# A change to a kernel

A Trainium2 kernel in Tile for eight cores. Each change is traced through the code before it is run; then its result is given, and at the end why.

## The inputs

From the reference program:

~~~python
D_MODEL = 1024
BATCH = 1
SEQ = 256
DEPTH = 2
N_BRANCHES = 4
BRANCH_WIDTH = D_MODEL // N_BRANCHES
MOBA_HEADS = 4
MOBA_HEAD_DIM = BRANCH_WIDTH // MOBA_HEADS
MOBA_BLOCK = 256
MOBA_TOPK = 3
Q_BLOCK = 128
CONV_WIDTH = 3
POOL_WINDOWS = (2, 4, 8, 16)
POOL_GROUP = BRANCH_WIDTH // len(POOL_WINDOWS)
DIFF_HEADS = 4
DIFF_V_DIM = BRANCH_WIDTH // DIFF_HEADS
DIFF_QK_DIM = DIFF_V_DIM // 2
REL_BUCKETS = 32
REL_MAX_DIST = 128
N_ATTN_HEADS = MOBA_HEADS + DIFF_HEADS
N_MIX_SLICES = 10
W_IN_WIDTH = N_MIX_SLICES * BRANCH_WIDTH + N_BRANCHES * D_MODEL
D_FF_DENSE = 2816
N_EXPERTS = 8
TOP_K_EXPERTS = 2
D_FF_EXPERT = 3584
N_DENSE = (DEPTH + 1) // 2
N_MOE = DEPTH // 2
RMS_EPS = 1e-6
SUBLN_EPS = 1e-5
NEG_INF = -1e30
kernel_name = "hybrid_moba_conv_pool_diffattn_moe"
_drawn_inputs = setup_float32
def setup_float32(seed: int = 0) -> dict:
    key = jax.random.key(0)
    ks = jax.random.split(key, 20)
    def nrm(k, shape, scale):
        return jax.random.normal(k, shape, jnp.float32) * scale
    return {
        "x": nrm(ks[0], (BATCH, SEQ, D_MODEL), 1.0),
        "bias_table": nrm(ks[1], (REL_BUCKETS, N_ATTN_HEADS), 0.5),
        "mix_norm_g": 1.0 + nrm(ks[2], (DEPTH, D_MODEL), 0.05),
        "w_in": nrm(ks[3], (DEPTH, D_MODEL, W_IN_WIDTH), D_MODEL ** -0.5),
        "conv_w": nrm(ks[4], (DEPTH, CONV_WIDTH, BRANCH_WIDTH), CONV_WIDTH ** -0.5),
        "pool_w": nrm(ks[5], (DEPTH, len(POOL_WINDOWS), POOL_GROUP, POOL_GROUP), POOL_GROUP ** -0.5),
        "pool_scale": 1.0 + nrm(ks[6], (DEPTH, BRANCH_WIDTH), 0.1),
        "diff_lambda": nrm(ks[7], (DEPTH, 4, DIFF_QK_DIM), 0.1),
        "diff_subln_g": 1.0 + nrm(ks[8], (DEPTH, DIFF_V_DIM), 0.05),
        "branch_proj": nrm(ks[9], (DEPTH, N_BRANCHES, BRANCH_WIDTH, D_MODEL), BRANCH_WIDTH ** -0.5),
        "w_out": nrm(ks[10], (DEPTH, D_MODEL, D_MODEL), D_MODEL ** -0.5),
        "ffn_norm_g": 1.0 + nrm(ks[11], (DEPTH, D_MODEL), 0.05),
        "dense_w1": nrm(ks[12], (N_DENSE, D_MODEL, D_FF_DENSE), D_MODEL ** -0.5),
        "dense_w3": nrm(ks[13], (N_DENSE, D_MODEL, D_FF_DENSE), D_MODEL ** -0.5),
        "dense_w2": nrm(ks[14], (N_DENSE, D_FF_DENSE, D_MODEL), D_FF_DENSE ** -0.5),
        "moe_router": nrm(ks[15], (N_MOE, D_MODEL, N_EXPERTS), D_MODEL ** -0.5),
        "moe_w1": nrm(ks[16], (N_MOE, N_EXPERTS, D_MODEL, D_FF_EXPERT), D_MODEL ** -0.5),
        "moe_w3": nrm(ks[17], (N_MOE, N_EXPERTS, D_MODEL, D_FF_EXPERT), D_MODEL ** -0.5),
        "moe_w2": nrm(ks[18], (N_MOE, N_EXPERTS, D_FF_EXPERT, D_MODEL), D_FF_EXPERT ** -0.5),
        "final_norm_g": 1.0 + nrm(ks[19], (D_MODEL,), 0.05),
    }
def setup_float32(seed=0):
    import zlib
    import numpy as np
    out = dict(_drawn_inputs(seed))
    spreads = {}
    factors = {}
    for name, (base, spread) in spreads.items():
        noise = np.random.default_rng([zlib.crc32(name.encode()), seed]).standard_normal(out[name].shape)
        drawn = base * np.exp(spread * noise) if base else spread * noise
        out[name] = __import__('jax').numpy.asarray(drawn.astype(out[name].dtype))
    for name, factor in factors.items():
        out[name] = (out[name] * factor).astype(out[name].dtype)
    return out
def setup_inputs():
    return {k: jnp.asarray(v).astype(jnp.bfloat16) for k, v in setup_float32(0).items()}
~~~

## The kernel

This version passes the check below. Parts that the changes do not touch are left out, as marked.

~~~python
import math
import numpy as np
import concourse.bass as bass
from concourse import mybir
AX = ("core_a", "core_b", "hbm")
BF = mybir.dt.bfloat16
HF = mybir.dt.float16
F32 = mybir.dt.float32
FR = mybir.dt.float32r
ACT = mybir.ActivationFunctionType
ALU = mybir.AluOpType
X = mybir.AxisListType.X
RG = [list(range(8))]
NT = 256
CAP = 104
EPS = 1e-6
SUBLN_EPS = 1e-5
NEG = -1e30
def input_shard_spec():
    return {
        "bias_table": (None, AX),
        "conv_w": (None, None, AX),
# ... lines 23 to 36 left out
def _bucket(d):
    n = np.maximum(d, 0)
    nf = np.maximum(n, 16).astype(np.float32)
    large = 16 + (np.log(nf / np.float32(16)) / np.float32(math.log(8.0)) * np.float32(16)).astype(np.int32)
    large = np.minimum(large, 31)
    return np.where(n < 16, n, large)
def _tables():
# ... lines 44 to 55 left out
    cst = np.zeros((8, 128, 16), np.float32)
    li = [0.8 - 0.6 * math.exp(-0.3 * l) for l in range(2)]
    for c in range(8):
# ... lines 59 to 66 left out
        cst[c, :, 4] = c
        cst[c, :, 5] = isd * (1 - li[0])
        cst[c, :, 6] = isd * (1 - li[1])
        cst[c, :, 7] = 1 - isd
        cst[c, :, 8:10] = -0.5 * isd
    a = np.arange(128)
    c128 = np.zeros((128, 3, 128), np.float32)
# ... lines 74 to 77 left out
    iota = np.broadcast_to(np.arange(1, 153, dtype=np.float32), (128, 152)).copy()
    return oh, pm, cst, c128, iota, li
def kernel(tc, ins, outs):
    import ml_dtypes
    nc = tc.nc
    V, S, T, G, SY = nc.vector, nc.scalar, nc.tensor, nc.gpsimd, nc.sync
# ... lines 84 to 92 left out
    KB = 1024
    W0 = 112 * KB
    with tc.sbuf_pool(name="wp", bufs=1) as wp, tc.sbuf_pool(name="cp", bufs=1) as cp, \
            tc.sbuf_pool(name="gp", bufs=3) as gp, tc.sbuf_pool(name="ap", bufs=1) as ap, \
            tc.sbuf_pool(name="mo", bufs=1) as mo, tc.psum_pool(name="pp", bufs=8) as pp:
        cnt = [0]
        def ps(shape, dtype=F32):
            cnt[0] += 1
            n = 1
            for q in shape[1:]:
                n *= q
            t = pp.tile([128, 2048 // mybir.dt.size(dtype)], dtype, tag="ps", name=f"ps{cnt[0]}")
            v = t[0:shape[0], 0:n]
            if len(shape) == 3:
                v = v.rearrange("p (a b) -> p a b", a=shape[1])
            return v
        def tmp(shape, dtype, tag, pool=None):
            cnt[0] += 1
            return (pool or ap).tile(shape, dtype, tag=tag, name=f"{tag}_{cnt[0]}")
        places = {}
        tops = {"early": 88 * KB, "mix": 88 * KB, "ffn": 88 * KB, "moe": 88 * KB}
        def region(phase):
            def alloc(shape, dtype, tag):
                n = mybir.dt.size(dtype)
                for q in shape[1:]:
                    n *= q
                n = (n + 31) // 32 * 32
                key = (phase, tag)
                if key not in places:
                    places[key] = tops[phase]
                    tops[phase] += n
                    assert tops[phase] <= 112 * KB, (phase, tag, tops)
                cnt[0] += 1
                return wp.tile(shape, dtype, name=f"{tag}_{cnt[0]}", offset=places[key])
            return alloc
        early, mix, ffn, moe = (region(p) for p in ("early", "mix", "ffn", "moe"))
        def after(dma, inst):
            tc.add_manual_dep(dma.ins, inst.ins.name, mybir.DependencyInfo(mybir.DependencyClass.Sync, mybir.DependencyReason.DATA), reason="pace")
        xin = early([128, 2, 1024], BF, "xin")
        xv = ins["x"][0].rearrange("(i p) d -> p i d", p=128)
        for i in range(2):
            SY.dma_start(out=xin[:, i, :], in_=xv[:, i, :])
        c128 = cp.tile([128, 3, 128], BF, name="c128")
        S.dma_start(out=c128[:], in_=c128_d[:, :].rearrange("p (a b) -> p a b", a=3))
        ident, tri, flipm = (c128[:, j, :] for j in range(3))
        prm = early([32, 128], BF, "prm")
        V.memset(prm[:], 0.0)
        S.dma_start(out=prm[0:8, :], in_=ins["mix_norm_g"][0].rearrange("(k p) -> k p", p=128))
        ohs = early([33, 512], BF, "ohs")
        G.dma_start(out=ohs[:], in_=oh_d[:, :])
        tcol = early([33, 1], BF, "tcol")
        V.memset(tcol[32:33, :], NEG)
        G.dma_start(out=tcol[0:32, :], in_=ins["bias_table"][:, :])
        prm2 = early([32, 128], BF, "prm2")
        V.memset(prm2[:], 0.0)
        G.dma_start(out=prm2[1:3, :], in_=ins["ffn_norm_g"][:, :])
        G.dma_start(out=prm2[3:4, :], in_=ins["final_norm_g"][:].rearrange("(a p) -> a p", a=1))
        G.dma_start(out=prm2[4:10, 64:96], in_=ins["conv_w"][:, :, :].rearrange("l i c -> (l i) c"))
        G.dma_start(out=prm2[10:12, 96:128], in_=ins["pool_scale"][:, :])
        G.dma_start(out=prm2[12:14, 0:64], in_=ins["diff_subln_g"][:, :])
        dl = early([128, 2, 4, 32], BF, "dl")
        G.dma_start(out=dl[:], in_=ins["diff_lambda"][:, :, :].rearrange("l a d -> (l a d)").partition_broadcast(128))
        identh = cp.tile([128, 128], HF, name="identh")
        G.tensor_copy(identh[:], ident)
        iota = cp.tile([128, 152], HF, name="iota")
        rt_b = cp.tile([128, 8], BF, name="rt_b")
        onesb = cp.tile([128, 128], BF, name="onesb")
        V.memset(onesb[:], 1.0)
        onesr = cp.tile([128, 128], FR, name="onesr")
        V.tensor_copy(onesr[:], onesb[:])
        mhalf = cp.tile([128, 2], F32, name="mhalf")
        V.memset(mhalf[:], -0.5)
        warm = cp.tile([128, 1], F32, name="warm")
        S.activation(warm[:], mhalf[:, 0:1], ACT.Exp)
        W = {}
        def w_tile(name, shape, off):
            W[name] = wp.tile(shape, BF, name=name, offset=off)
            return W[name]
        gate_on = [None]
        def ld(out, in_):
            d = SY.dma_start(out=out, in_=in_)
            if gate_on[0] is not None:
                after(d, gate_on[0])
        def mix_tiles(l, off):
            for nm, shape, n in (("wqk", [128, 8, 128], 2048), ("wvp", [128, 8, 128], 2048), ("wcv", [128, 8, 96], 1536),
                                 ("wg", [128, 4, 8, 128], 8192), ("pj", [128, 8, 128], 2048), ("wo", [128, 8, 128], 2048), ("pw", [128, 32], 64)):
                w_tile(f"{nm}{l}", shape, off)
                off += n
            return off
        def load_qkv(l):
            w = ins["w_in"][l].rearrange("(k p) n -> p k n", p=128)
            base = (pid % 4) * 64 + (pid // 4) * 1792
            for j in range(3):
                ld(W[f"wqk{l}"][:, :, 64 * j:64 * j + 64] if j < 2 else W[f"wvp{l}"][:, :, 0:64], w[:, :, bass.ds(base + 256 * j, 64)])
            ld(W[f"wvp{l}"][:, :, 64:128], w[:, :, bass.ds((pid // 2) * 64 + 1536, 64)])
        def load_cv(l):
            w = ins["w_in"][l].rearrange("(k p) n -> p k n", p=128)
            for j in range(3):
                ld(W[f"wcv{l}"][:, :, 32 * j:32 * j + 32], w[:, :, bass.ds(pid * 32 + 768 + 256 * j, 32)])
            ld(W[f"pw{l}"][0:64, :], ins["pool_w"][l, 0])
        def load_g(l, bs):
            w = ins["w_in"][l].rearrange("(k p) n -> p k n", p=128)
            for b in bs:
                ld(W[f"wg{l}"][:, b, :, :], w[:, :, bass.ds(pid * 128 + 2560 + 1024 * b, 128)])
        def load_po(l):
            bp, pj = ins["branch_proj"][l], W[f"pj{l}"]
            for b, p0, h0, nr, nh in ((0, 0, 0, 4, 4), (3, 64, 0, 4, 4), (1, 0, 4, 8, 2), (2, 0, 6, 8, 2)):
                ld(pj[p0:p0 + 16 * nr, h0:h0 + nh, :], bp[b].rearrange("(q h) n -> q h n", h=nh))
            ld(W[f"wo{l}"][:], ins["w_out"][l].rearrange("(p k) n -> p k n", p=128))
        off = mix_tiles(0, W0)
        for nm, shape, n in (("d1", [128, 8, 352], 5632), ("d3", [128, 8, 352], 5632), ("d2", [128, 3, 1024], 6144)):
            w_tile(nm, shape, off)
            off += n
        mix_tiles(1, off)
        cst = cp.tile([128, 16], F32, name="cst")
        xo_b = early([128, 2, 128], BF, "xo_b")
        PM = wp.tile([128, 2, 256], BF, name="PM", offset=W0 + 55 * KB)
        def first_small():
            SY.dma_start(out=cst[:], in_=cst_d[bass.ds(pid, 1), :, :].rearrange("a p n -> (a p) n"))
            SY.dma_start(out=PM[:], in_=pm_d[bass.ds(pid, 1), :, :].rearrange("a p (i t) -> (a p) i t", i=2))
            SY.dma_start(out=prm2[0:1, :], in_=ins["mix_norm_g"][1:2, bass.ds(pid * 128, 128)])
            SY.dma_start(out=xo_b[:], in_=xv[:, :, bass.ds(pid * 128, 128)])
        load_qkv(0)
        first_small()
# ... lines 217 to 227 left out
        def half(which, q, h):
            lst, src, o = ((mw1, s1, 0), (mw2, s2, W0), (mw3, s3, 56 * KB))[which - 1]
            if lst[q] is None:
                shape = [128, 4, 1024] if which == 2 else [128, 8, 512]
                lst[q] = wp.tile(shape, BF, name=f"mw{which}_{q}", offset=o + 8 * KB * q)
            if which == 2:
                ld(lst[q][:, 2 * h:2 * h + 2, :], src[:, 4 * q + 2 * h:4 * q + 2 * h + 2, :])
            else:
                ld(lst[q][:, 4 * h:4 * h + 4, :], src[:, 4 * h:4 * h + 4, 512 * q:512 * q + 512])
        order = [(w, q, h) for q in range(7) for w in (1, 3) for h in range(2)] + [(2, q, h) for q in range(7) for h in range(2)]
        def moe_next(n):
            for _ in range(n):
                half(*order.pop(0))
        def at(inst):
            gate_on[0] = inst
        def warm_pe(src, n):
            pd = ps([128, 256])
            for _ in range(n):
                T.matmul(pd, lhsT=identh[:], rhs=src, start=True, stop=True)
        ss = cp.tile([128, 2], F32, name="ss0")
        junk = early([128, 1024], BF, "junk")
        for i in range(2):
            S.activation(junk[:], xin[:, i, :], ACT.Square, scale=1.0 / 32, accum_out=ss[:, i:i + 1])
        px = [ps([128, 512], BF).rearrange("p (k t) -> p k t", k=2) for _ in range(4)]
        for i in range(2):
            for k in range(8):
                T.transpose(px[k // 2][:, k % 2, 128 * i:128 * i + 128], xin[:, i, 128 * k:128 * k + 128], ident)
        pt = ps([128, 8], BF)
        T.transpose(pt, prm[0:8, :], ident[0:8, 0:8])
        g0 = cp.tile([128, 8], F32, name="g0")
        V.tensor_copy(g0[:], pt)
        pb = ps([1, 512])
        T.matmul(pb, lhsT=tcol[:], rhs=ohs[:], start=True, stop=True)
        brow = early([1, 512], BF, "brow")
        V.tensor_copy(brow[:], pb)
        BT = wp.tile([128, 2, 256], BF, name="BT", offset=W0 + 54 * KB)
        bw = brow[0:1, :]
        for i in (1, 0):
            n = 128 * (i + 1)
            S.dma_start(out=BT[:, i, 0:n], in_=bass.AP(tensor=bw.tensor, offset=bw.offset + 128 - 128 * i, ap=[list(bw.ap[0]), [1, 128], [1, n]]))
        rtok = tmp([128, 2], F32, "rtok")
        V.tensor_scalar(ss[:], ss[:], EPS, None, op0=ALU.add)
        G.tensor_tensor(rtok[:], ss[:], mhalf[:], op=ALU.pow)
        XG = tmp([128, 8, 256], HF, "gath", gp)
        for k in range(8):
            if k in (2, 4, 7):
                S.activation(XG[:, k, :], px[k // 2][:, k % 2, :], ACT.Copy, scale=g0[:, k:k + 1])
            else:
                V.tensor_scalar(XG[:, k, :], px[k // 2][:, k % 2, :], g0[:, k:k + 1], None, op0=ALU.mult)
        def bcast(rtok):
            dg = tmp([128, 2, 128], FR, "dg")
            pR = ps([128, 256])
            for i in range(2):
                V.tensor_scalar(dg[:, i, :], ident, rtok[:, i:i + 1], None, op0=ALU.mult)
                T.matmul(pR[:, 128 * i:128 * i + 128], lhsT=onesr[:], rhs=dg[:, i, :], start=True, stop=True)
            R = tmp([128, 256], F32, "R")
            S.copy(out=R[:], in_=pR)
            return R
        GM1, GF0, GF1, GFIN, CW, PSC, SLN = 0, 1, 2, 3, 4, 10, 12
        par = cp.tile([128, 32], F32, name="par")
        rt = cp.tile([128, 8], F32, name="rt")
        cdg = cp.tile([128, 2, 3, 32], HF, name="cdg")
        gsub = cp.tile([128, 2], F32, name="gsub")
        ls = cp.tile([128, 4], F32, name="ls")
        le = cp.tile([128, 4], F32, name="le")
        neglam = cp.tile([128, 2], F32, name="neglam")
        lamv = cp.tile([128, 2, 2], F32, name="lamv")
        V.memset(lamv[:], 1.0)
        xT = cp.tile([128, 256], F32, name="xT")
        xgo = cp.tile([128, 256], F32, name="xgo")
        gh = cp.tile([128, 4], F32, name="gh")
        lp = early([128, 4, 32], F32, "lp")
        G.tensor_tensor(lp[:].rearrange("p (l a) d -> p l a d", l=2), dl[:, :, 0::2, :], dl[:, :, 1::2, :], op=ALU.mult)
        def params():
            pt = ps([128, 32], BF)
            T.transpose(pt, prm2[:], ident[0:32, 0:32])
            V.tensor_copy(par[:], pt)
            V.tensor_reduce(ls[:], lp[:], axis=X, op=ALU.add)
            S.activation(le[:], ls[:], ACT.Exp)
            for l in range(2):
                V.tensor_tensor(neglam[:, l:l + 1], le[:, 2 * l + 1:2 * l + 2], le[:, 2 * l:2 * l + 1], op=ALU.subtract)
                V.tensor_scalar(lamv[:, l, 1:2], neglam[:, l:l + 1], -lam_init[l], cst[:, 2:3], op0=ALU.add, op1=ALU.mult)
            for j in range(6):
                G.tensor_scalar(cdg[64:96, j // 3, j % 3, :], identh[64:96, 64:96], par[64:96, CW + j:CW + j + 1], None, op0=ALU.mult)
        def params2():
            for l in range(2):
                V.tensor_scalar(gsub[:, l:l + 1], par[:, SLN + l:SLN + l + 1], cst[:, 5 + l:6 + l], cst[:, 7:8], op0=ALU.mult, op1=ALU.add)
            V.tensor_scalar(gh[:], par[:, 0:4], 0.5, None, op0=ALU.mult)
            px = ps([128, 256], BF)
            for i in range(2):
                T.transpose(px[:, 128 * i:128 * i + 128], xo_b[:, i, :], ident)
            S.copy(out=xT[:], in_=px)
            G.tensor_scalar(xgo[:], xT[:], par[:, GF0:GF0 + 1], None, op0=ALU.mult)
            G.tensor_copy(rt[:], rt_b[:])
        def gather(src, pat="R p f -> S p R f", **kw):
            dst = tmp([128, 8, 256], HF, "gath", gp)
            how = "rearrange" if "p S f" in pat.split("->")[0] else "repeat"
            with tc.collective(replica_groups=RG, shared_outs=[dst[:]], sems=1) as cc:
                inc = cc.remote_dma_broadcast_einops(dst[:], src, remote_sem=cc.sems[0], **{how: pat}, **kw)
                cc.wait_inc(cc.sems[0], inc, acquire=[dst[:]])
            return dst
        def residual(psrc):
            V.scalar_tensor_tensor(xT[:], in0=psrc, scalar=0.5, in1=xT[:], op0=ALU.mult, op1=ALU.add)
        def scaled(out, psrc, gcol):
            return V.scalar_tensor_tensor(out, in0=psrc, scalar=gh[:, gcol:gcol + 1], in1=xgo[:], op0=ALU.mult, op1=ALU.add)
        def prescale(gcol):
            V.tensor_scalar(xgo[:], xT[:], par[:, gcol:gcol + 1], None, op0=ALU.mult)
        def norm_hop(psrc, gcol, gnext):
            xg = tmp([128, 256], HF, "xg")
            scaled(xg[:], psrc, gcol)
            residual(psrc)
            sq = tmp([128, 256], BF, "sq")
            S.activation(sq[:], xT[:], ACT.Square, scale=1.0 / 32)
            pr = ps([128, 2])
            for i in range(2):
                T.matmul(pr[:, i:i + 1], lhsT=sq[:, 128 * i:128 * i + 128], rhs=onesb[:, 0:1], start=True, stop=True)
            warm_pe(xg[:], 10)
            row = tmp([128, 2], F32, "row")
            gC = V.tensor_scalar(row[:], pr, EPS / 8, None, op0=ALU.add)
            at(gC)
            if gcol == GF0:
                load_g(1, (1, 2, 3))
                load_po(1)
                moe_next(2)
            else:
                moe_next(8)
            xgT = tmp([128, 8, 256], HF, "gath", gp)
            rows = tmp([128, 8, 2], F32, "rows")
            with tc.collective(replica_groups=RG, shared_outs=[xgT[:], rows[:]], sems=2) as cc:
# ... lines 357 to 359 left out
                cc.wait_inc(cc.sems[1], i2, acquire=[rows[:]])
            prescale(gnext)
            rsum = tmp([128, 2], F32, "rsum")
            V.tensor_reduce(rsum[:], rows[:].rearrange("p r f -> p f r"), axis=X, op=ALU.add)
            rtok = tmp([128, 2], F32, "rtok")
            G.tensor_tensor(rtok[:], rsum[:], mhalf[:], op=ALU.pow)
            return xgT, rtok
        def mixer(l, XG, R, rtok):
# ... lines 368 to 372 left out
            if R is None:
                R = bcast(rtok)
# ... lines 375 to 377 left out
            Q = mix([64, 2, 256], HF, "Q")
            K = mix([64, 256], HF, "K")
            V.tensor_tensor(K[:], pq[64:128], R[64:128, :], op=ALU.mult)
            for m in range(2):
                V.scalar_tensor_tensor(Q[:, m, :], in0=pq[0:64], scalar=cst[0:64, m:m + 1], in1=R[0:64, :], op0=ALU.mult, op1=ALU.mult)
            sc = [ps([128, 2, 128]), ps([128, 2, 256])]
            for i in (1, 0):
                for m in range(2):
                    T.matmul(sc[i][:, m, :], lhsT=flipm, rhs=BT[:, i, 0:128 * (i + 1)], start=True, stop=False)
                    T.matmul(sc[i][:, m, :], lhsT=Q[:, m, 128 * i:128 * i + 128], rhs=K[:, 0:128 * (i + 1)], start=False, stop=True)
            if l == 0:
                params()
            nm = [mix([128, 2], F32, f"nm{i}") for i in range(2)]
            sm = [mix([128, 2], F32, f"sm{i}") for i in range(2)]
            E = [mix([128, 2, 128], HF, "E0"), mix([128, 2, 256], HF, "E1")]
            for i in (1, 0):
                V.tensor_reduce(nm[i][:], sc[i], axis=X, op=ALU.max, negate=True)
                for m in range(2):
                    S.activation(E[i][:, m, :], sc[i][:, m, :], ACT.Exp, bias=nm[i][:, m:m + 1], accum_out=sm[i][:, m:m + 1])
            pv = ps([128, 2, 128])
            for i in range(2):
                for k in range(8):
                    T.matmul(pv[:, i, :], lhsT=XG[:, k, 128 * i:128 * i + 128], rhs=wvp[:, k, :], start=k == 0, stop=k == 7)
            cv = mix([96, 3, 256], F32, "cv")
            u = mix([96, 258], HF, "u")
            G.memset(u[64:96, 0:2], 0.0)
            for j in (2, 0, 1):
                V.tensor_tensor(cv[64:96, j, :], pc[32 * j:32 * j + 32], R[32 * j:32 * j + 32, :], op=ALU.mult)
            VP = mix([128, 2, 128], HF, "VP")
            G.tensor_tensor(u[64:96, 2:258], cv[64:96, 2, :], cv[64:96, 0, :], op=ALU.mult)
            th = mix([128, 4, 256], HF, "th")
            def gates(h):
                pg = ps([128, 2, 256])
                for b in range(2):
                    for k in range(8):
                        T.matmul(pg[:, b, :], lhsT=wg[:, 2 * h + b, k, :], rhs=XG[:, k, :], start=k == 0, stop=k == 7)
                return pg
            def gate_act(h, pg):
                z = mix([128, 2, 256], F32, f"z{h}")
                for b in range(2):
                    V.tensor_tensor(z[:, b, :], pg[:, b, :], R[:], op=ALU.mult)
                S.activation(th[:, 2 * h:2 * h + 2, :], z[:], ACT.Tanh, scale=0.5)
            pg0 = gates(0)
            if l == 0:
                params2()
            rs = [mix([128, 2], F32, f"rs{i}") for i in range(2)]
            dm = [mix([128, 2, 128], HF, f"dm{i}") for i in range(2)]
            pa = [ps([128, 128]), ps([128, 2, 128])]
            AT = [mix([128, 128], HF, "AT0"), mix([128, 2, 128], HF, "AT1")]
            for i in (1, 0):
                V.reciprocal(rs[i][:], sm[i][:])
                V.tensor_tensor(rs[i][:], rs[i][:], lamv[:, l, :], op=ALU.mult)
                for m in range(2):
                    V.tensor_scalar(dm[i][:, m, :], identh[:], rs[i][:, m:m + 1], None, op0=ALU.mult)
                V.tensor_scalar(VP[:, 1 - i, :], pv[:, 1 - i, :], rtok[:, 1 - i:2 - i], None, op0=ALU.mult)
            for i in (1, 0):
                for kt in range(i + 1):
                    for m in range(2):
                        T.matmul(pa[1][:, kt, :] if i else pa[0], lhsT=E[i][:, m, 128 * kt:128 * kt + 128], rhs=dm[i][:, m, :], start=m == 0, stop=m == 1)
                if i:
                    S.copy(out=AT[1][:], in_=pa[1])
                else:
                    V.tensor_copy(AT[0][:], pa[0])
            po = ps([128, 2, 64])
            T.matmul(po[:, 1, :], lhsT=AT[1][:, 0, :], rhs=VP[:, 0, 0:64], start=True, stop=False)
            T.matmul(po[:, 1, :], lhsT=AT[1][:, 1, :], rhs=VP[:, 1, 0:64], start=False, stop=True)
            T.matmul(po[:, 0, :], lhsT=AT[0][:], rhs=VP[:, 0, 0:64], start=True, stop=True)
            warm_pe(AT[1][:].rearrange("p a b -> p (a b)"), 10)
            so = mix([128, 2], F32, "so")
            jk = mix([128, 64], BF, "jk")
            for i in (1, 0):
                S.activation(jk[:], po[:, i, :], ACT.Square, scale=0.125, accum_out=so[:, i:i + 1])
            V.tensor_scalar(so[:], so[:], SUBLN_EPS, None, op0=ALU.add)
            rr = mix([128, 2], F32, "rr")
            G.tensor_tensor(rr[:], so[:], cst[:, 8:10], op=ALU.pow)
            on = mix([128, 2, 64], HF, "on")
            V.tensor_copy(on[:], po)
            pl = ps([64, 256])
            for i in range(2):
                T.matmul(pl, lhsT=VP[:, i, 64:128], rhs=PM[:, i, :], start=i == 0, stop=i == 1)
            plb = mix([64, 256], HF, "plb")
            S.copy(out=plb[:], in_=pl)
            pcv = ps([128, 256])
            for j in range(3):
                T.matmul(pcv[64:96], lhsT=cdg[64:96, l, j, :], rhs=u[64:96, j:j + 256], start=j == 0, stop=j == 2, tile_position=(64, 64))
            V.tensor_tensor(mine[64:96, :], pcv[64:96], cv[64:96, 1, :], op=ALU.mult)
            py = ps([128, 256])
            T.matmul(py[96:128], lhsT=pw[0:64, :], rhs=plb[:], start=True, stop=True, tile_position=(0, 96))
            S.activation(mine[96:128, :], py[96:128], ACT.Copy, scale=par[96:128, PSC + l:PSC + l + 1])
            dn = mix([128, 2, 128], HF, "dn")
            pn = ps([64, 256])
            for i in range(2):
                V.tensor_scalar(dn[:, i, :], identh[:], rr[:, i:i + 1], None, op0=ALU.mult)
                T.matmul(pn[:, 128 * i:128 * i + 128], lhsT=on[:, i, :], rhs=dn[:, i, :], start=True, stop=True)
            gA = V.tensor_scalar(mine[0:64, :], pn, gsub[0:64, l:l + 1], None, op0=ALU.mult)
            at(gA)
            if l == 0:
                ld(W["d2"][:, 0:2, :], ins["dense_w2"][0, 0:256].rearrange("(k p) n -> p k n", p=128))
                ld(W["d2"][0:96, 2, :], ins["dense_w2"][0, 256:352])
                load_qkv(1)
            else:
                moe_next(2)
            Y = tmp([128, 8, 256], HF, "gath", gp)
            parts = ((64, 96, 4, 6, 2), (96, 128, 6, 8, 2), (0, 64, 0, 4, 4))
            with tc.collective(replica_groups=RG, shared_outs=[Y[:]], sems=3) as cc:
                incs = [cc.remote_dma_broadcast_einops(Y[:, h0:h1, :], mine[p0:p1, :], remote_sem=sem, repeat="R (p h) f -> S (R p) h f", sizes={"h": nh})
                        for sem, (p0, p1, h0, h1, nh) in zip(cc.sems, parts)]
                for sem, inc, (_, _, h0, h1, _) in zip(cc.sems, incs, parts):
                    cc.wait_inc(sem, inc, acquire=[Y[:, h0:h1, :]])
            pg1 = gates(1)
            gate_act(0, pg0)
            gate_act(1, pg1)
            pps = [ps([128, 2, 256]) for _ in range(2)]
            for b, (p0, p1, hs) in enumerate(((0, 64, range(4)), (0, 128, (4, 5)), (0, 128, (6, 7)), (64, 128, range(4)))):
                for h in hs:
                    T.matmul(pps[b // 2][:, b % 2, :], lhsT=pj[p0:p1, h, :], rhs=Y[p0:p1, h, :], start=h == hs[0], stop=h == hs[-1], tile_position=(p0, 0))
            mm = mix([128, 4, 256], HF, "mm")
            for h in range(2):
                V.scalar_tensor_tensor(mm[:, 2 * h:2 * h + 2, :], in0=th[:, 2 * h:2 * h + 2, :], scalar=1.0, in1=pps[h], op0=ALU.add, op1=ALU.mult)
            m2 = mix([128, 2, 256], HF, "m2")
            V.tensor_tensor(m2[:], mm[:, 0:2, :], mm[:, 2:4, :], op=ALU.add)
            mg = tmp([128, 256], HF, "mg")
            gB = V.tensor_tensor(mg[:], m2[:, 0, :], m2[:, 1, :], op=ALU.add)
            at(gB)
            if l == 0:
                load_cv(1)
                load_g(1, (0,))
            else:
                moe_next(2)
            warm_pe(mg[:], 13)
            MG = gather(mg[:], pat="R (p h) f -> S (R p) h f", sizes={"h": 8})
            pw_ = ps([128, 256])
            for k in range(8):
                T.matmul(pw_, lhsT=wo[:, k, :], rhs=MG[:, k, :], start=k == 0, stop=k == 7)
            return pw_
        def scatter_evac(parts, snd, add=False):
            for h in range(4):
                d = snd[:, 2 * h:2 * h + 2, :]
                if add:
                    r = V.tensor_tensor(d, parts[h], d, op=ALU.add)
                elif h % 2:
                    r = V.tensor_copy(d, parts[h])
                else:
                    r = S.copy(out=d, in_=parts[h])
            return r
        def reduce_hop(snd):
            RV = gather(snd[:], pat="R p S f -> S p R f")
            pr = ps([128, 256])
            for k in range(8):
                T.matmul(pr, lhsT=identh[:], rhs=RV[:, k, :], start=k == 0, stop=k == 7)
            return pr
        XG, rtok = norm_hop(mixer(0, XG, None, rtok), GF0, GM1)
        gT = ffn([128, 3, 256], HF, "gT")
        R = None
        for j in range(3):
            M = 128 if j < 2 else 96
            pa = ps([128, 2, 256])
            for w, d in enumerate(("d1", "d3")):
                for k in range(8):
                    T.matmul(pa[0:M, w, :], lhsT=W[d][:, k, 128 * j:128 * j + M], rhs=XG[:, k, :], start=k == 0, stop=k == 7)
                if R is None:
                    R = bcast(rtok)
            z = ffn([128, 2, 256], F32, f"z{j}")
            for w in range(2):
                V.tensor_tensor(z[0:M, w, :], pa[0:M, w, :], R[0:M, :], op=ALU.mult)
            t = ffn([128, 256], F32, f"tf{j}")
            S.activation(t[0:M, :], z[0:M, 0, :], ACT.Tanh, scale=0.5)
            V.scalar_tensor_tensor(t[0:M, :], in0=t[0:M, :], scalar=1.0, in1=z[0:M, 0, :], op0=ALU.add, op1=ALU.mult)
            V.tensor_tensor(gT[0:M, j, :], t[0:M, :], z[0:M, 1, :], op=ALU.mult)
        parts = []
        for h in range(4):
            po = ps([128, 2, 256])
            for e in range(2):
                m = 2 * h + e
                for j in range(3):
                    M = 128 if j < 2 else 96
                    T.matmul(po[:, e, :], lhsT=W["d2"][0:M, j, 128 * m:128 * m + 128], rhs=gT[0:M, j, :], start=j == 0, stop=j == 2)
            parts.append(po)
        snd = tmp([128, 8, 256], HF, "gath", gp)
        at(scatter_evac(parts, snd))
        moe_next(1)
        warm_pe(snd[:, 7, :], 18)
        XG, rtok = norm_hop(reduce_hop(snd), GM1, GF1)
        pr = mixer(1, XG, None, rtok)
        xg = moe([128, 256], F32, "xgf")
        residual(pr)
        scaled(xg[:], pr, GF1)
        sqf = moe([128, 256], BF, "sqf")
        S.activation(sqf[:], xT[:], ACT.Square, scale=1.0 / 32)
        xgb = tmp([128, 256], HF, "xg")
        V.tensor_copy(xgb[:], xg[:])
        prescale(GFIN)
        pt = ps([128, 256], HF)
        pl = ps([128, 2, 16])
        for i in range(2):
            T.matmul(pl[:, i, 0:8], lhsT=xg[:, 128 * i:128 * i + 128], rhs=rt[:], start=True, stop=True)
            T.matmul(pl[:, i, 8:9], lhsT=sqf[:, 128 * i:128 * i + 128], rhs=onesb[:, 0:1], start=True, stop=True)
        for i in range(2):
            T.transpose(pt[:, 128 * i:128 * i + 128], xgb[:, 128 * i:128 * i + 128], identh[:])
        lg = tmp([128, 2, 9], F32, "lg")
        V.tensor_copy(lg[:], pl[:, :, 0:9])
        tm = tmp([128, 256], HF, "xg")
        at(S.copy(out=tm[:], in_=pt))
        moe_next(len(order))
        XT = tmp([128, 8, 256], HF, "gath", gp)
        LG = cp.tile([128, 8, 18], F32, name="LG")
        with tc.collective(replica_groups=RG, shared_outs=[XT[:], LG[:]], sems=2) as cc:
            i2 = cc.remote_dma_broadcast_einops(LG[:], lg[:].rearrange("p a b -> p (a b)"), remote_sem=cc.sems[1], repeat="R p f -> S p R f")
# ... lines 586 to 588 left out
        lgs = cp.tile([128, 2, 9], F32, name="lgs")
        V.tensor_reduce(lgs[:].rearrange("p a b -> p (a b)"), LG[:].rearrange("p r f -> p f r"), axis=X, op=ALU.add)
        rm = cp.tile([128, 2], F32, name="rm")
        V.tensor_scalar(rm[:], lgs[:, :, 8], EPS, None, op0=ALU.add)
        G.tensor_tensor(rm[:], rm[:], mhalf[:], op=ALU.pow)
        m8 = cp.tile([128, 2, 8], F32, name="m8")
        ix = cp.tile([128, 2, 8], mybir.dt.uint32, name="ix")
# ... lines 596 to 598 left out
        eq = cp.tile([128, 2, 2], F32, name="eq")
        V.tensor_scalar(eq[:], ix[:, :, 0:2], cst[:, 4:5], None, op0=ALU.is_equal)
        mask = cp.tile([128, 2], F32, name="mask")
        V.tensor_reduce(mask[:], eq[:], axis=X, op=ALU.add)
        maskb = cp.tile([128, 2], BF, name="maskb")
        V.tensor_copy(maskb[:], mask[:])
# ... lines 605 to 610 left out
        pos = cp.tile([128, 2], F32, name="pos")
        V.tensor_tensor(pos[:], ppos[:, 0:2], mask[:], op=ALU.mult)
        ntok = cp.tile([1, 1], mybir.dt.int32, name="ntok")
        def sel_tile(c0, n, scal, tag):
            t = tmp([128, 2, n], HF, tag)
            p = pos
            if c0:
                p = tmp([128, 2], F32, tag + "p")
                V.tensor_scalar(p[:], pos[:], -float(c0), None, op0=ALU.add)
            for i in range(2):
                V.tensor_scalar(t[:, i, :], iota[:, 0:n], p[:, i:i + 1], scal[:, i:i + 1], op0=ALU.is_equal, op1=ALU.mult)
            return t
        sel0 = sel_tile(0, CAP, rm, "sel")
        V.tensor_copy(ntok[:], ppos[0:1, 2:3])
        dd = cp.tile([128, 2], F32, name="dd")
        V.tensor_tensor(dd[:], m8[:, :, 1], m8[:, :, 0], op=ALU.subtract)
        V.tensor_tensor(dd[:], dd[:], rm[:], op=ALU.mult)
        ee = cp.tile([128, 2], F32, name="ee")
        S.activation(ee[:], dd[:], ACT.Exp)
        w12 = cp.tile([128, 2, 2], F32, name="w12")
# ... lines 631 to 634 left out
        gate = cp.tile([128, 2], F32, name="gate")
        V.tensor_reduce(gate[:], eq[:], axis=X, op=ALU.add)
        def expert_pass(c0, C, sel):
            nf = 512 // C
            HG = mo.tile([128, 8, C], HF, name=f"HG{c0}", offset=8512)
# ... lines 640 to 659 left out
            GT = mo.tile([128, 28, C], HF, name=f"GT{c0}", offset=0)
            groups = [(f, min(nf, 28 - f)) for f in range(0, 28, nf)]
            for gi, (f0, n) in enumerate(groups):
# ... lines 663 to 668 left out
                t = mo.tile([128, nf, C], HF, name=f"mt{c0}_{gi}", offset=10944)
# ... lines 670 to 673 left out
            for ci, (a, M) in enumerate(chunks):
                Ysb = mo.tile([128, 1024], HF, name=f"Ysb{c0}_{ci}", offset=8512) if ci == 0 else tmp([24, 1024], HF, "Ysb1")
# ... lines 676 to 684 left out
            for h in range(4):
                po = ps([128, 2, 256])
                for e in range(2):
                    m = 2 * h + e
                    for ci, (a, M) in enumerate(chunks):
                        T.matmul(po[:, e, :], lhsT=Ys[ci][0:M, 128 * m:128 * m + 128], rhs=selT[ci][0:M, :], start=ci == 0, stop=ci == len(chunks) - 1)
                parts.append(po)
            return parts
        snd = tmp([128, 8, 256], HF, "gath", gp)
        scatter_evac(expert_pass(0, CAP, sel0), snd)
        nreg = nc.values_load(ntok[0:1, 0:1], min_val=0, max_val=256)
        with tc.If(nreg > CAP):
            scatter_evac(expert_pass(CAP, 256 - CAP, sel_tile(CAP, 256 - CAP, rm, "selo")), snd, add=True)
        pr = reduce_hop(snd)
        xgb = tmp([128, 256], HF, "xg")
        residual(pr)
        scaled(xgb[:], pr, GFIN)
        sqf = tmp([128, 256], BF, "sq")
        S.activation(sqf[:], xT[:], ACT.Square, scale=1.0 / 32)
        pt = ps([128, 256], HF)
        pl = ps([128, 2])
        for i in range(2):
            T.transpose(pt[:, 128 * i:128 * i + 128], xgb[:, 128 * i:128 * i + 128], identh[:])
        for i in range(2):
            T.matmul(pl[:, i:i + 1], lhsT=sqf[:, 128 * i:128 * i + 128], rhs=onesb[:, 0:1], start=True, stop=True)
        tm = tmp([128, 256], HF, "xg")
        S.copy(out=tm[:], in_=pt)
        lg = tmp([128, 2], F32, "lgf")
        V.tensor_scalar(lg[:], pl, EPS / 8, None, op0=ALU.add)
        XT2 = tmp([128, 8, 256], HF, "gath", gp)
        LG2 = cp.tile([128, 8, 2], F32, name="LG2")
# ... lines 716 to 720 left out
        l2 = cp.tile([128, 2], F32, name="l2")
        V.tensor_reduce(l2[:], LG2[:].rearrange("p r f -> p f r"), axis=X, op=ALU.add)
        rf = cp.tile([128, 2], F32, name="rf")
        G.tensor_tensor(rf[:], l2[:], mhalf[:], op=ALU.pow)
        fin = mo.tile([128, 2, 8, 128], BF, name="fin", offset=0)
        x2v = XT2[:].rearrange("p r (i d) -> p i r d", i=2)
        V.tensor_scalar(fin[:, 0], x2v[:, 0], rf[:, 0:1], None, op0=ALU.mult)
        V.tensor_scalar(fin[:, 1], x2v[:, 1], rf[:, 1:2], None, op0=ALU.mult)
        for i in range(2):
            (SY if i else S).dma_start(out=out[0, 128 * i:128 * i + 128, :], in_=fin[:, i].rearrange("p r d -> p (r d)"))
~~~

## The check

Each version is built for the chip and then run in the instruction-level simulator with its race detector on. The run must end, and the outputs must be finite and agree with the reference within bounds. A version can fail by a data race, a semaphore race, a deadlock, NaN or inf, wrong values, a read of memory that it has not written, or a refusal by the build. The simulator fills memory that was never written with NaN and refuses most reads of bytes that still belong to an earlier tile. Tile gives a tile its slot at its first write; tiles of one tag take their slots in the order in which the code first writes them, while other ready work may be reordered; a deadlock over slots is found when the kernel is built.

## Change 1, to the kernel above

~~~diff
--- before.py
+++ after.py
@@ -244,6 +244,8 @@
             pd = ps([128, 256])
             for _ in range(n):
                 T.matmul(pd, lhsT=identh[:], rhs=src, start=True, stop=True)
+        order_guard = tc.manual_schedule(engines={mybir.EngineType.PE, mybir.EngineType.DVE, mybir.EngineType.Activation})
+        order_guard.__enter__()
         ss = cp.tile([128, 2], F32, name="ss0")
         junk = early([128, 1024], BF, "junk")
         for i in range(2):
@@ -264,7 +266,7 @@
         bw = brow[0:1, :]
         for i in (1, 0):
             n = 128 * (i + 1)
-            S.dma_start(out=BT[:, i, 0:n], in_=bass.AP(tensor=bw.tensor, offset=bw.offset + 128 - 128 * i, ap=[list(bw.ap[0]), [1, 128], [1, n]]))
+            G.dma_start(out=BT[:, i, 0:n], in_=bass.AP(tensor=bw.tensor, offset=bw.offset + 128 - 128 * i, ap=[list(bw.ap[0]), [1, 128], [1, n]]))
         rtok = tmp([128, 2], F32, "rtok")
         V.tensor_scalar(ss[:], ss[:], EPS, None, op0=ALU.add)
         G.tensor_tensor(rtok[:], ss[:], mhalf[:], op=ALU.pow)
@@ -307,11 +309,11 @@
             for l in range(2):
                 V.tensor_tensor(neglam[:, l:l + 1], le[:, 2 * l + 1:2 * l + 2], le[:, 2 * l:2 * l + 1], op=ALU.subtract)
                 V.tensor_scalar(lamv[:, l, 1:2], neglam[:, l:l + 1], -lam_init[l], cst[:, 2:3], op0=ALU.add, op1=ALU.mult)
+            for l in range(2):
+                V.tensor_scalar(gsub[:, l:l + 1], par[:, SLN + l:SLN + l + 1], cst[:, 5 + l:6 + l], cst[:, 7:8], op0=ALU.mult, op1=ALU.add)
             for j in range(6):
                 G.tensor_scalar(cdg[64:96, j // 3, j % 3, :], identh[64:96, 64:96], par[64:96, CW + j:CW + j + 1], None, op0=ALU.mult)
         def params2():
-            for l in range(2):
-                V.tensor_scalar(gsub[:, l:l + 1], par[:, SLN + l:SLN + l + 1], cst[:, 5 + l:6 + l], cst[:, 7:8], op0=ALU.mult, op1=ALU.add)
             V.tensor_scalar(gh[:], par[:, 0:4], 0.5, None, op0=ALU.mult)
             px = ps([128, 256], BF)
             for i in range(2):
@@ -385,8 +387,6 @@
                 for m in range(2):
                     T.matmul(sc[i][:, m, :], lhsT=flipm, rhs=BT[:, i, 0:128 * (i + 1)], start=True, stop=False)
                     T.matmul(sc[i][:, m, :], lhsT=Q[:, m, 128 * i:128 * i + 128], rhs=K[:, 0:128 * (i + 1)], start=False, stop=True)
-            if l == 0:
-                params()
             nm = [mix([128, 2], F32, f"nm{i}") for i in range(2)]
             sm = [mix([128, 2], F32, f"sm{i}") for i in range(2)]
             E = [mix([128, 2, 128], HF, "E0"), mix([128, 2, 256], HF, "E1")]
@@ -394,6 +394,8 @@
                 V.tensor_reduce(nm[i][:], sc[i], axis=X, op=ALU.max, negate=True)
                 for m in range(2):
                     S.activation(E[i][:, m, :], sc[i][:, m, :], ACT.Exp, bias=nm[i][:, m:m + 1], accum_out=sm[i][:, m:m + 1])
+            if l == 0:
+                params()
             pv = ps([128, 2, 128])
             for i in range(2):
                 for k in range(8):
@@ -418,8 +420,6 @@
                     V.tensor_tensor(z[:, b, :], pg[:, b, :], R[:], op=ALU.mult)
                 S.activation(th[:, 2 * h:2 * h + 2, :], z[:], ACT.Tanh, scale=0.5)
             pg0 = gates(0)
-            if l == 0:
-                params2()
             rs = [mix([128, 2], F32, f"rs{i}") for i in range(2)]
             dm = [mix([128, 2, 128], HF, f"dm{i}") for i in range(2)]
             pa = [ps([128, 128]), ps([128, 2, 128])]
@@ -439,31 +439,31 @@
                 else:
                     V.tensor_copy(AT[0][:], pa[0])
             po = ps([128, 2, 64])
+            pl = ps([64, 256])
+            for i in range(2):
+                T.matmul(pl, lhsT=VP[:, i, 64:128], rhs=PM[:, i, :], start=i == 0, stop=i == 1)
             T.matmul(po[:, 1, :], lhsT=AT[1][:, 0, :], rhs=VP[:, 0, 0:64], start=True, stop=False)
             T.matmul(po[:, 1, :], lhsT=AT[1][:, 1, :], rhs=VP[:, 1, 0:64], start=False, stop=True)
             T.matmul(po[:, 0, :], lhsT=AT[0][:], rhs=VP[:, 0, 0:64], start=True, stop=True)
-            warm_pe(AT[1][:].rearrange("p a b -> p (a b)"), 10)
-            so = mix([128, 2], F32, "so")
-            jk = mix([128, 64], BF, "jk")
-            for i in (1, 0):
-                S.activation(jk[:], po[:, i, :], ACT.Square, scale=0.125, accum_out=so[:, i:i + 1])
-            V.tensor_scalar(so[:], so[:], SUBLN_EPS, None, op0=ALU.add)
-            rr = mix([128, 2], F32, "rr")
-            G.tensor_tensor(rr[:], so[:], cst[:, 8:10], op=ALU.pow)
-            on = mix([128, 2, 64], HF, "on")
-            V.tensor_copy(on[:], po)
-            pl = ps([64, 256])
-            for i in range(2):
-                T.matmul(pl, lhsT=VP[:, i, 64:128], rhs=PM[:, i, :], start=i == 0, stop=i == 1)
             plb = mix([64, 256], HF, "plb")
             S.copy(out=plb[:], in_=pl)
             pcv = ps([128, 256])
             for j in range(3):
                 T.matmul(pcv[64:96], lhsT=cdg[64:96, l, j, :], rhs=u[64:96, j:j + 256], start=j == 0, stop=j == 2, tile_position=(64, 64))
+            so = mix([128, 2], F32, "so")
+            jk = mix([128, 64], BF, "jk")
+            for i in (1, 0):
+                S.activation(jk[:], po[:, i, :], ACT.Square, scale=0.125, accum_out=so[:, i:i + 1])
+            on = mix([128, 2, 64], HF, "on")
+            V.tensor_copy(on[:], po)
             V.tensor_tensor(mine[64:96, :], pcv[64:96], cv[64:96, 1, :], op=ALU.mult)
+            V.tensor_scalar(so[:], so[:], SUBLN_EPS, None, op0=ALU.add)
+            rr = mix([128, 2], F32, "rr")
+            G.tensor_tensor(rr[:], so[:], cst[:, 8:10], op=ALU.pow)
             py = ps([128, 256])
             T.matmul(py[96:128], lhsT=pw[0:64, :], rhs=plb[:], start=True, stop=True, tile_position=(0, 96))
             S.activation(mine[96:128, :], py[96:128], ACT.Copy, scale=par[96:128, PSC + l:PSC + l + 1])
+            warm_pe(AT[1][:].rearrange("p a b -> p (a b)"), 10)
             dn = mix([128, 2, 128], HF, "dn")
             pn = ps([64, 256])
             for i in range(2):
@@ -484,6 +484,8 @@
                         for sem, (p0, p1, h0, h1, nh) in zip(cc.sems, parts)]
                 for sem, inc, (_, _, h0, h1, _) in zip(cc.sems, incs, parts):
                     cc.wait_inc(sem, inc, acquire=[Y[:, h0:h1, :]])
+            if l == 0:
+                params2()
             pg1 = gates(1)
             gate_act(0, pg0)
             gate_act(1, pg1)
@@ -566,7 +568,6 @@
         S.activation(sqf[:], xT[:], ACT.Square, scale=1.0 / 32)
         xgb = tmp([128, 256], HF, "xg")
         V.tensor_copy(xgb[:], xg[:])
-        prescale(GFIN)
         pt = ps([128, 256], HF)
         pl = ps([128, 2, 16])
         for i in range(2):
@@ -576,6 +577,7 @@
             T.transpose(pt[:, 128 * i:128 * i + 128], xgb[:, 128 * i:128 * i + 128], identh[:])
         lg = tmp([128, 2, 9], F32, "lg")
         V.tensor_copy(lg[:], pl[:, :, 0:9])
+        prescale(GFIN)
         tm = tmp([128, 256], HF, "xg")
         at(S.copy(out=tm[:], in_=pt))
         moe_next(len(order))
@@ -728,3 +730,4 @@
         V.tensor_scalar(fin[:, 1], x2v[:, 1], rf[:, 1:2], None, op0=ALU.mult)
         for i in range(2):
             (SY if i else S).dma_start(out=out[0, 128 * i:128 * i + 128, :], in_=fin[:, i].rearrange("p r d -> p (r d)"))
+        order_guard.__exit__(None, None, None)
~~~

### Trace

1. Hunks, in order.
 - `tc.manual_schedule(engines={PE, DVE, Activation})` opens before `ss0` and closes after the output DMAs.
 - The two `BT` loads move from `S.dma_start` to `G.dma_start`.
 - The `gsub` writes move from `params2` into `params`.
 - `params()` moves below the Exp activations, past `nm`, `sm`, `E`.
 - `params2()` moves from after `gates(0)` to after the `Y` collective. It reads `xo_b` and `par`, and writes `gh`, `xT`, `xgo`, `rt`.
 - `pl`, `plb`, `pcv` move up; `so`, `jk`, `on`, `rr` and the warm matmuls move down (tag `ps`, phase `mix`).
 - `prescale(GFIN)` moves below the `lg` copy.

2. `BT` on GpSimd: source `brow` and destination `BT` are both BF, so no cast is involved. The Trainium skill's DMA page lets GpSimd issue plain DMAs as software descriptors; the access pattern is unchanged. `V.tensor_copy(brow[:], pb)` writes the source first, and the score matmuls read `BT` as a tracked tile. Legal and ordered.

3. `gsub` in `params`: it reads `par`, copied a few lines above from `pt`, and `cst`, loaded by `first_small()`. Its first reader is `gA`, later. `lamv` is written in `params` before `rs[i]` multiplies by it, and `cdg` before `pcv`. These hold.

4. `gh`, `xT`, `xgo` in the later `params2`: first readers are `scaled` and `residual` in `norm_hop(mixer(0, ...))`, after the mixer returns. The values are there by name. The source `xo_b`, however, is an `early` tile, so its address matters now that the read is late.

5. Early addresses, bytes past 88 KiB. `xin` 0–4096, `prm` 4096–4352, `ohs` 4352–5376, `tcol` (rounded to 32) 5376–5408, `prm2` 5408–5664, `dl` 5664–6176, `xo_b` 6176–6688. Then, if no early tile stands in the hidden lines after it, `junk` to 8736, `brow` to 9760, `lp` to 10272.

6. Mix addresses start from the same 88 KiB: `tops = {"early": 88 * KB, "mix": 88 * KB, ...}`. Mixer lines before `Q` are partly left out and may hold a mix tile such as `mine`; call its size b. From b: `Q` 0–1024, `K` –1536, `nm`/`sm` –1664, `E0` –2176, `E1` –3200, `cv` –6272, `u` –6816, `VP` –7328. With b = 0, `cv` takes 96 bytes of `xo_b` and `u` the rest. With b = 512, `cv` is 3712–6784 and covers `xo_b` wholly.

7. Can the unseen b remove the overlap? Tiles after `VP` add `th` 2048, `rs` 64, `dm` 1024, `AT` 768, `so`/`jk`/`rr` 192, `on` 256, `plb` 512, `dn` 512, `z0`/`z1` 4096, `mm` 2048, `m2` 1024: total 19872. The assertion at 112 KiB allows 24576, so b is at most 4704. The span b to b+7328 then always contains 6176–6688, and every tile in it is first written before the new `params2()` call.

8. How did the earlier code live with `cv` before `params2()`? The slot bytes must be free before `cv` takes its first write, and `xo_b` is freed only after its accessors, including `T.transpose(px[...], xo_b[:, i, :], ident)`. That transpose needs only `xo_b` and `ident`, so a scheduler free to reorder could issue it ahead of `cv`.

9. With PE, DVE and Activation held to written order, that escape is gone. For b = 512: DVE's `V.tensor_tensor(cv[64:96, j, :], pc..., R...)` waits for the `xo_b` transposes. Those sit on PE behind the `pcv`, `pn` and `py` matmuls. `pn` reads `on` and `dn`, which DVE writes after `cv`; `pcv` reads `u`, formed from `cv`. PE waits on DVE and DVE on PE. For b = 0 the same ring closes through `cv` or `u`. For other b, `Q`, `K`, `E1` or `VP` is the blocked tile, each feeding PE work written before `params2`.

10. Is the `params` move also caught? `prm2` at 5408 is read after `E1`, which ends at 3200 + b; with b = 512 there is no contact. `lp` lies far above. This one is clear for small b.

11. PSUM: from `pg0` on come `pa` twice, `po`, `pl`, `pcv`, `py`, the warm tile and `pn`. `pg0` stays live until `gate_act`; `pa` is freed by the `AT` copies, and slots come from a free pool. No stall is shown.

12. `prescale(GFIN)`: `xgo` is read by `scaled(xg[:], pr, GF1)` earlier on DVE and next by the last `scaled`. Sound. The reordered `so`, `rr`, `on` keep writer before reader.

13. Weighing: the `xo_b` address cycle is met in the first mixer on every schedule that honours the new guard, and no data hazard comes before it. The forecast is a deadlock over slots, found when the kernel is built.

Verdict before the run: it deadlocks (chance of passing: 10 in 100).

### Result

The version deadlocked.

~~~text
concourse.bass_interp.DeadlockException: Deadlock detected!
Tile u_38_345 (needed by I-346, InstMemset from kernel.py::405) is waiting for a slot of tag 'offset=96384 bytes=544 bufs=1 align_bytes=32' of pool 'wp' (bufs=1); live tiles on the bytes of that tag's free slots: xo_b_7_166.
Tile cv_37_344 (needed by I-347, InstTensorTensor from kernel.py::407) is waiting for a slot of tag 'offset=93312 bytes=3072 bufs=1 align_bytes=32' of pool 'wp' (bufs=1); live tiles on the bytes of that tag's free slots: xo_b_7_166.
If tiles on the same bytes must be live at the same time, give one of them other bytes, for example with offset= or a larger ring window.
Core 0, ins I-348, InstTensorTensor from kernel.py::407 deadlocked waiting for instruction I-347, InstTensorTensor from kernel.py::407 to start in instruction I-348
Core 0, ins I-349, InstTensorTensor from kernel.py::407 deadlocked waiting for instruction I-347, InstTensorTensor from kernel.py::407 to start in instruction I-349
Core 0, ins I-351, InstTensorTensor from kernel.py::409 deadlocked waiting for instruction I-347, InstTensorTensor from kernel.py::407 to complete in instruction I-351
Core 0, ins I-351, InstTensorTensor from kernel.py::409 deadlocked waiting for instruction I-348, InstTensorTensor from kernel.py::407 to complete in instruction I-351
Core 0, ins I-378, InstReciprocal from kernel.py::428 deadlocked waiting for instruction I-349, InstTensorTensor from kernel.py::407 to start in instruction I-378
Core 0, ins I-379, InstTensorTensor from kernel.py::429 deadlocked waiting for instruction I-378, InstReciprocal from kernel.py::428 to complete in instruction I-379
Core 0, ins I-380, InstTensorScalarPtr from kernel.py::431 deadlocked waiting for instruction I-379, InstTensorTensor from kernel.py::429 to complete in instruction I-380
Core 0, ins I-381, InstTensorScalarPtr from kernel.py::431 deadlocked waiting for instruction I-379, InstTensorTensor from kernel.py::429 to complete in instruction I-381
[cut]
~~~

## Trying a fix

Steps 8 and 9 name this fault, with step 6's b = 0: `cv_37_344` ends at 93312 + 3072 = 96384, 96 bytes into live `xo_b_7_166` at 96288; `u_38_345` starts at 96384. The message is cut. `xo_b` needs bytes outside the mix region, keeping `params2` late.

~~~diff
--- before.py
+++ after.py
@@ -206,5 +206,5 @@
         mix_tiles(1, off)
         cst = cp.tile([128, 16], F32, name="cst")
-        xo_b = early([128, 2, 128], BF, "xo_b")
+        xo_b = wp.tile([128, 2, 128], BF, name="xo_b", offset=W0 + 53 * KB)
         PM = wp.tile([128, 2, 256], BF, name="PM", offset=W0 + 55 * KB)
         def first_small():
~~~

Printed weights end at W0 + 53376. `xo_b` takes 54272 to 54784, below `BT` at 55296, so no mixer tile waits for it; `mw2_6` comes much later. `junk`, `brow` and `lp` move down 512 bytes, and their last uses precede the mix tiles over them. `prm2` is read before `cv`. PSUM stays within eight live tiles. Left-out lines, the GpSimd `BT` load and the `tc.If` under the guard remain the risks; a pass is more likely than not. Chance of passing: 77 in 100.

The patched version passed the check.

The run confirms that moving `xo_b` ends the deadlock and that the `tc.If` under the guard builds; the patched version was not run on a chip. The patch cures the fault, adds no order and gives up no part of the change, only 512 free bytes below `BT`. "PSUM stays within eight live tiles" rested partly on left-out lines. Unused bytes above the mix tiles, such as 110 KiB, look equally possible.

## Why change 1 failed

A tile waits for its first write while a live tile holds any of its bytes, as the message says. `early` and `mix` both start at 88 KiB, so a late read of an early tile can block the mixer.

The guard is not needed to close the cycle. Tiles of one tag are first written in code order, and `px` of `params2()` and `pcv` both have tag `ps`. The change puts `px` after `pcv`, whose matmuls read `u`.

Before the change, `px` followed the `ps` tiles only up to `pg0`, and none of the printed ones needs `cv` or `u`. The transposes could therefore run first and free `xo_b`.

On a chip. The build stops while the instructions are being ordered, so no program exists and nothing reaches a chip.

The trace in hindsight. The cause was reached: step 9 decided it, on the addresses of steps 5 and 6, and the unseen b was 0.

False in step 9: "For other b, `Q`, `K`, `E1` or `VP` is the blocked tile". With step 7's limit of 4704, `xo_b` starts between 1472 and 6176 past the first byte of `Q`, so `Q` (0–1024) and `VP` (6816–7328) can never be it. False in step 8: the transpose does not need "only `xo_b` and `ident`", because it also needs a slot of tag `ps`. Step 9 therefore credits the guard with too much.

Step 9 also rested on the unprinted meaning of `manual_schedule`. The message bears it out for DVE, where the `V.reciprocal` waits for a `cv` write, whose data it does not read, "to start". The patched version agrees with steps 10 to 12, since no second fault stopped it.

To carry over. When a change fixes engine order or moves a tile's last read later, compare that tile's bytes with every tile placed at an overlapping offset and first written earlier. Then see whether the read now queues, on its engine or for the slot of its output tile, behind work that needs those writes.
